# A change to a kernel

A Trainium2 kernel in raw Bass. Each change is traced through the code before it is run; then its result is given, and at the end why.

## The inputs

From the reference program:

~~~python
D_MODEL = 1024
BATCH = 1
SEQ = 512
DEPTH = 2
GRID_W = 64
CTX_LEN = 256
EPS = 1e-6
N_BRANCH = 4
BR_W = 512
CONV_K = 31
RET_HEADS = 4
RET_DIM = BR_W // RET_HEADS
MLSTM_HEADS = 4
MLSTM_DIM = BR_W // MLSTM_HEADS
MLSTM_CONV_K = 3
MLSTM_GATES = 4 * MLSTM_HEADS
ATTN_HEADS = 8
ATTN_KV_HEADS = 2
ATTN_DIM = BR_W // ATTN_HEADS
WINDOW = 128
BLOCK = 128
CHUNK = 128
ROPE_BASE = 10000.0
NEG_INIT = -1e30
PEER_HEADS = 8
PEER_KEYS = 128
PEER_EXPERTS = PEER_KEYS * PEER_KEYS
PEER_QDIM = 256
PEER_TOPK = 16
PEER_TOKENS = 128
CONV_IN = 2 * BR_W
RET_IN = 4 * BR_W
MLSTM_IN = 4 * BR_W + MLSTM_GATES
ATTN_IN = ATTN_HEADS * ATTN_DIM + 2 * ATTN_KV_HEADS * ATTN_DIM
GATE_IN = N_BRANCH * D_MODEL
IN_SPLITS = (CONV_IN, RET_IN, MLSTM_IN, ATTN_IN, GATE_IN)
P_IN = CONV_IN + RET_IN + MLSTM_IN + ATTN_IN + GATE_IN
kernel_name = "hybrid_gated_dit_peer_block"
~~~

The reference program's inputs, by name, type and shape:

~~~text
x: float32 [1, 512, 1024]
c: float32 [1, 1024]
ctx: float32 [1, 256, 1024]
c_ctx: float32 [1024]
mod_w: float32 [2, 1024, 6144]
mod_b: float32 [2, 6144]
norm1_g: float32 [2, 1024]
norm2_g: float32 [2, 1024]
w_in: float32 [2, 1024, 10000]
conv_w: float32 [2, 31, 512]
conv_b: float32 [2, 512]
conv_ln_g: float32 [2, 512]
conv_ln_b: float32 [2, 512]
ret_decay: float32 [2, 2, 4]
mlstm_conv_w: float32 [2, 3, 1024]
mlstm_conv_b: float32 [2, 1024]
mlstm_gate_b: float32 [2, 4, 4]
attn_sink: float32 [2, 8]
w_branch: float32 [2, 4, 512, 1024]
w_out: float32 [2, 1024, 1024]
peer_wq: float32 [2, 1024, 2048]
peer_keys: float32 [2, 2, 128, 128]
peer_u: float32 [2, 16384, 1024]
peer_v: float32 [2, 16384, 1024]
final_g: float32 [1024]
~~~

## The kernel

This version passes the check below. Parts that the changes do not touch are left out, as marked.

~~~python
from contextlib import ExitStack
from typing import NamedTuple
import numpy as np
import concourse.bass as bass
from concourse import mybir
P = 128
D = 1024
KD = D // P
CTX, LAT = 256, 512
TOK = CTX + LAT
NB = TOK // P
CB = CTX // P
DEPTH = 2
GRID_W = 64
BR = 512
BB = BR // P
# ... lines 17 to 23 left out
SLOTS = HEADS * TOPK
FINAL_AFTER = SLOTS + SLOTS // 4
NSCORE = 2 * HEADS * KEYS
# ... lines 27 to 32 left out
W = 256
WIDE = 2 * W
QK = KD // 2
# ... lines 36 to 60 left out
C1, L1 = Pass("c1", 1, 0, CTX, False), Pass("l1", 1, CTX, LAT, True)
PASSES = (C0, L0, C1, L1)
def blocks_of(p):
    return list(range(p.t0 // P, (p.t0 + p.n) // P))
# ... lines 65 to 69 left out
    nb = p.n // P
    return [d for d in range(2) if p.t0 or c != (0 if d == 0 else nb - 1)]
def next_dirs(p, c):
    nb = p.n // P
    return [d for d in range(2) if p.t0 == 0 or c != (nb - 1 if d == 0 else 0)]
def chunk_at(p, d, n):
    nb = p.n // P
# ... lines 77 to 88 left out
    buffer, before = {}, {}
# ... lines 90 to 109 left out
LEAD = 12
CONST = {}
def const_table():
    parts, at = [], 0
# ... lines 114 to 125 left out
        first = (d % (2 * nf)) < nf
# ... lines 127 to 157 left out
WOVEN = ("c0", "l1")
def woven(p):
# ... lines 160 to 168 stand in the diff
        s += [f"ret{h}"] * (h == 0 or not late(p)) + [f"rets{h}"]
    s += ["rows", "mlss0", "mls1", "mlss1", "attn"] + ["conv"] * late(p)
    return s + ([f"{x}{f}" for f in range(len(halves_of(p))) for x in ("merge", "out", "query")] if p.out else [])
STAGES = [("mod", "mod")] + [(s, p.name) for p in PASSES for s in pass_stages(p)] + [("final", "final")]
class Flow:
    def __init__(self, nc, ctx, known):
        self.nc, self.ctx, self.known = nc, ctx, known
        self.sems, self.count, self.marks = {}, {}, {}
# ... lines 177 to 181 left out
    def done(self, ins, sem, step=None, by=1):
        ins.then_inc(self.sem(sem), by)
        self.count[sem] += by
        if step is not None:
            self.marks[step] = (sem, self.count[sem])
        return ins
    def at(self, *step):
        sem, value = self.known[step] if self.known else ("first_building", 1)
        return self.sem(sem), value
    def mark(self, step, sem):
        self.sem(sem)
        self.marks[step] = (sem, self.count[sem])
def alternate(a, b, each=1):
    live = [a, b]
    while live:
        for g in list(live):
            for _ in range(each if g is b else 1):
                try:
                    cost = next(g)
# ... lines 201 to 206 left out
    for cost in a:
# ... lines 208 to 215 left out
def first(g, n):
    for _ in range(n):
        yield next(g)
# ... lines 219 to 225 stand in the diff
        for e in range(4):
            order.append(("quad", g, e))
# ... lines 228 to 232 left out
def late_units(p):
    part, taps = iter([(x, e) for x in merge_parts(p, 0)[0] for e in range(2)]), iter([("taps", h, x) for h in range(2) for x in range(8)])
# ... lines 235 to 238 left out
    order = [("conv", "conv_g", 0), ("conv", "conv_a", 0)] + merged(1) + some(2)
    order += [("conv", "conv_g", 1)] + some(2) + [("conv", "conv_a", 1)] + some(2)
    for _ in range(5):
# ... lines 242 to 245 left out
def merge_parts(p, f):
    every = [(j, i) for j in range(D // WIDE) for i in range(4)]
    if woven(p) and f == 0:
        return [x for x in every if x[1] < 3], [x for x in every if x[1] == 3]
# ... lines 250 to 255 stand in the diff
    return [(0, x) for x in range(4 if p.t0 == 0 else 0, 8)] + [(1, x) for x in range(8)]
def build(nc, ins, out, known):
    ctx = ExitStack()
    with ctx:
        fl = Flow(nc, ctx, known)
        at = fl.at
        SIZE = 53100
        arena = ctx.enter_context(nc.sbuf_tensor("arena", [P, SIZE], F32))
# ... lines 264 to 281 left out
        MA = take(SIZE - top[0])
# ... lines 283 to 312 left out
        def rows4(a, b):
            return a.rearrange("p (b t) -> p b t", b=b)
# ... lines 315 to 333 left out
        def HTk(p):
            return HT[:, 0:KD * p.n].rearrange("p (k t) -> p k t", k=KD)
# ... lines 336 to 342 left out
        def conv_work(p):
            if late(p):
                cp, sg = lay(4 * BB * LAT + KD * W + D, BB * (p.n + TAPS - 1), 2 * p.n)
                return rows4(cp, BB), rows4(sg, 2), rows4(cp[:, 0:BB * p.n], BB), sg[:, 0:p.n]
            if p.t0:
                cp, sg = lay(5 * D, BB * (p.n + TAPS - 1), 2 * p.n)
                sq, rs = lay(5 * D + BB * (p.n + TAPS - 1) + 2 * p.n, BB * p.n, p.n)
                return rows4(cp, BB), rows4(sg, 2), rows4(sq, BB), rs
            cp, sg, sq, rs = lay(MAN - (BB * (p.n + TAPS - 1) + 7 * p.n), BB * (p.n + TAPS - 1), 2 * p.n, BB * p.n, p.n)
            return rows4(cp, BB), rows4(sg, 2), rows4(sq, BB), rs
# ... lines 353 to 383 left out
        def mls_work(p, h=0):
            nb = p.n // P
            base = 3 * BB * LAT if p.out else 0
            if woven(p):
                early = 2 * p.n, 2 * p.n, nb * 2 * E1, nb * 2 * E1, nb * 2 * P, p.n, p.n, p.n, p.n, p.n, KD * P
# ... lines 389 to 410 left out
        def attn_work(p):
# ... lines 412 to 419 left out
            return dict(K=k, Kb=rows4(k, NB), V=rows4(v_, NB), raw=rows4(s_[:, 0:2 * p.n], 2),
                        S=s_.rearrange("p (s g n) -> p s g n", s=2, g=2), PT=pt.rearrange("p (g j i) -> p g j i", g=2, j=5),
                        diag=dg.rearrange("p (s g i) -> p s g i", s=2, g=2))
# ... lines 423 to 428 stand in the diff
            return ga, sc2, sh2, g2
        H2T = HT.rearrange("p (k f t) -> p k f t", k=KD, f=2)[:, :, 0, :]
        def query_pair(n):
            return ACC[:, 2 * n:2 * n + 2, :].rearrange("p k t -> p (k t)") if n < KD // 2 else \
                H2[:, (n - KD // 2) // 2, (n % 2) * WIDE:(n % 2 + 1) * WIDE]
# ... lines 434 to 441 left out
        def peer_work(call):
# ... lines 443 to 450 left out
            return dict(dots=dots, act=ac, w=w_, ws=WSP.rearrange("p (g x) -> p g x", g=4),
                        idxu=[iu.bitcast(U32)[:, x * SLOTS:(x + 1) * SLOTS] for x in range(2)],
                        idxt=[it.bitcast(U32)[:, x * SLOTS:(x + 1) * SLOTS] for x in range(IDX_RING)],
                        gate=[gt[:, x * SLOTS:(x + 1) * SLOTS] for x in range(2)],
# ... lines 455 to 457 left out
                        sif=rows4(sif, 16), cand=cand, cand2=cand2, cv=rows4(cv, HEADS), cif=ci.bitcast(U32),
                        ci=rows4(ci.bitcast(U32), HEADS), cu=i2.bitcast(U32), cf=cf, i1=i1, i2=i2,
                        ce=rows4(ce, HEADS), csum=cs)
# ... lines 461 to 466 stand in the diff
        def plan(name, parts):
# ... lines 468 to 479 left out
        def plan_gate(l, pn, f, j, i):
            plan_wide(("gate", pn, f, j, i), w_in[l], C_GATE + i * D + j * WIDE)
# ... lines 482 to 495 left out
        for p in PASSES:
            l, pn = p.l, p.name
            v = w_view(w_in[l], KD)
# ... lines 499 to 504 stand in the diff
                        plan((tag, pn, h), cols(conv_cols[tag] + h * W))
# ... lines 506 to 527 left out
            for f in range(len(halves_of(p))):
                parts = merge_parts(p, f)
                if late(p) and f == 0:
                    for what, *n in late_units(p):
                        if what == "conv":
                            plan((n[0], pn, n[1]), cols(conv_cols[n[0]] + n[1] * W))
                        if what == "merge":
                            (j, i), e = n
                            (plan_gate if e == 0 else plan_branch)(l, pn, f, j, i)
# ... lines 537 to 543 stand in the diff
                for g in range(HEADS // 2):
                    plan_wide(("wq", pn, f, g), ins["peer_wq"][l], g * WIDE)
        SLOT = {name: n for n, (name, _) in enumerate(PLAN)}
# ... lines 547 to 554 left out
        class Thread:
# ... lines 556 to 564 left out
            def stage(self, s):
                self.finish()
                self.part(s[1])
                n = STAGES.index(s)
                self.stg = s
                for other in ENG if n else ():
                    self.eng.wait_ge(*at("end", other, STAGES[n - 1]))
            def step(self, *step):
                fl.count[self.sem] += 1
                if step:
                    fl.marks[step] = (self.sem, fl.count[self.sem])
                return fl.sem(self.sem), 1
            def latest(self, but=0):
                return fl.sem(self.sem), fl.count[self.sem] - but
        def side_by_side(win, main, side, steps, share, costs=None):
            each = known[("cost", win)] if known else []
            total, past, given = sum(each) or 1.0, 0.0, 0
            for n, cost in enumerate(main):
                if costs is not None:
                    costs.append(cost)
                past += each[n] if each else 0.0
                while given < min(steps, int(steps * past / (total * share))) if each else False:
                    next(side)
                    given += 1
            for _ in range(steps - given):
                next(side)
# ... lines 591 to 593 left out
        def bank_of(name):
            return banks[banks_of[name]]
        @block.tensor
        def _(eng):
            mn, pr = Thread(eng, "tensor"), Thread(eng, "tensor")
            md = Thread(eng, "tensor")
            mm = nc.tensor.matmul
            def turn(dst, src, eye):
                return nc.tensor.transpose(dst, src, eye)
            def bank(name, ring=None):
                if ring is None:
                    x = taken["next"] % taken["banks"]
                    taken["next"] = x + 1
                else:
                    x = BESIDE[ring][taken[ring] % len(BESIDE[ring])]
                    taken[ring] += 1
                banks_of[name] = x
                if x in last_in:
                    eng.wait_ge(*at("read", last_in[x]))
                last_in[x] = name
                return banks[x]
# ... lines 615 to 620 left out
            def weight_wide(name):
                n = SLOT[name]
                eng.wait_ge(*at("loaded", name))
                return WRr[:, n % RING, :].rearrange("p (k n) -> p k n", k=QK)
            def used(name):
                fl.mark(("used", name), mn.sem)
# ... lines 627 to 667 left out
            def mod_group(th, l, g):
                b = bank(("mod", l, g), None if (l, g) in MOD_NOW else "mod")
                for half in range(KD // MOD_K):
# ... lines 671 to 678 left out
                    fl.mark(("used", name), th.sem)
                fl.mark(("full", ("mod", l, g)), th.sem)
# ... lines 681 to 684 left out
            def norm(p):
                mn.stage(("norm", p.name))
                if p is C0:
                    for _ in range(p.n // P + 1):
                        yield 0.1
                    return
                yield from norm_blocks(p, 0, token_parts(p)[0][1] // P)
            def norm_blocks(p, x0, x1):
                _, xn, _ = norm_work()
                for x in range(x0, x1):
                    t = blocks_of(p)[x]
                    for half in range(2):
                        b = bank(("xT", p.name, t, half))
                        eng.wait_ge(*at("xn", p.name, t))
                        for k in range(4):
                            kk = half * 4 + k
                            i = turn(b[:, k * P:(k + 1) * P], xn[:, x % 2, kk * P:(kk + 1) * P], ident)
                        i.then_inc(*mn.step("full", ("xT", p.name, t, half)))
                    yield 2.2
                yield 0.1
            def conv(p):
                mn.stage(("conv", p.name))
                yield from conv_part(p, 0)
            def conv_part(p, part):
                lo, hi = token_parts(p)[part]
                for h in range(2):
                    for tag in ("conv_g", "conv_a"):
                        for m in range(2):
                            w = weight((tag, p.name, h))
                            b = bank((tag, p.name, 2 * h + m, part))
                            for k in range(KD):
                                if k == KD // 2:
                                    yield (hi - lo) / 512 * 3.45
                                i = mm(b[:, 0:hi - lo], w[:, k, m * P:(m + 1) * P], HTk(p)[:, k, lo:hi], start=(k == 0), stop=(k == KD - 1))
                            i.then_inc(*mn.step("full", (tag, p.name, 2 * h + m, part)))
# ... lines 720 to 728 stand in the diff
                for half in range(2):
                    eng.wait_ge(*at("read", ("xT", p.name, blocks_of(p)[-1], half)))
                yield from conv_part(p, 1)
# ... lines 732 to 747 left out
            def conv_end(p):
                _, _, sq, _ = conv_work(p)
                for what, src in (("mean", YS(p, 0)), ("var", sq)):
# ... lines 751 to 754 left out
                    i.then_inc(*mn.step("full", ("conv", what, p.name)))
# ... lines 756 to 949 left out
            def attn_mix(p):
# ... lines 951 to 953 left out
                ring = ("attn" if p.t0 else "attn_c") if woven(p) else None
# ... lines 955 to 976 left out
                    fl.mark(("full", ("as", pn, t, f, 0)), mn.sem)
# ... lines 978 to 1023 left out
                        fl.mark(("probs_back", pn) + seq[x - 1], mn.sem)
                    yield 5.2 if p.t0 else 2.6
# ... lines 1026 to 1053 stand in the diff
                        b = bank(("branch", pn, f, j, i_, q), ring)
                        for m in range(2):
                            for k in range(BB):
                                i = mm(b[:, m * W:(m + 1) * W], w[:, k, (2 * q + m) * P:(2 * q + m + 1) * P], YS(p, i_)[:, k, half],
                                       start=(k == 0), stop=(k == BB - 1))
                        i.then_inc(*mn.step("full", ("branch", pn, f, j, i_, q)))
# ... lines 1060 to 1062 left out
            def outp(p, f):
                mn.stage((f"out{f}", p.name))
                pn = p.name
                def transposed(x, t):
                    for half in range(2):
# ... lines 1068 to 1072 left out
                        i.then_inc(*mn.step("full", ("hT", pn, t, half)))
# ... lines 1074 to 1134 left out
                nc.tensor.transpose(banks[5][:, at_col:at_col + P], src, ident).then_inc(*th.step("full", name))
# ... lines 1136 to 1164 left out
            def mixer(p):
                yield from norm(p)
                yield from normed(p)
# ... lines 1168 to 1205 left out
            costs = []
# ... lines 1207 to 1210 left out
            side, costs = peer(PC0), []
# ... lines 1212 to 1216 left out
            side, costs = peer(PL0), []
            side_by_side("t0", tail(L0, 1), side, ROUTE + SLOTS, 1.0, costs)
            fl.marks[("cost", "t0")] = costs
# ... lines 1220 to 1229 stand in the diff
            pr.part("peer2")
            share_banks(len(banks))
            for _ in rest(L1):
                pass
            share_banks(BANKS)
            side, costs = peer(PL1), []
# ... lines 1236 to 1242 left out
        def _(eng):
# ... lines 1244 to 1251 left out
                v.tensor_tensor(raw, b[:, 0:p.n], const(sin), ALU.mult).then_inc(*mn.step("read", (tag + "_rot", p.name, m)))
# ... lines 1253 to 1286 left out
            def norm(p):
                mn.stage(("norm", p.name))
                l, pn = p.l, p.name
                if p is C0:
                    for x in range(p.n // P):
                        scaled_shifted(p, x)
                        yield 0
                    yield 0
                    return
                if p.t0 == 0:
                    eng.wait_ge(*at("layer", l))
                    for s in range(2):
                        v.scalar_tensor_tensor(SC1[:, s * KD:(s + 1) * KD], SC1[:, s * KD:(s + 1) * KD], 1.0,
                                               par("n1g"), ALU.add, ALU.mult).then_inc(*mn.step())
                    fl.mark(("sc1", l), mn.sem)
                    decays(l)
                yield from norm_blocks(p, 0, token_parts(p)[0][1] // P)
# ... lines 1304 to 1309 left out
            def row_scaled(p, x):
# ... lines 1311 to 1316 left out
                if x >= 2:
                    eng.wait_ge(*at("full", ("xT", pn, t - 2, 1)))
                v.tensor_scalar(xn[:, x % 2, :], norm_rows(p, x), RSB[:, t:t + 1], None, ALU.mult).then_inc(*mn.step("xn", pn, t))
            def scaled_shifted(p, x):
                pn, t, s = p.name, blocks_of(p)[x], 0 if p.t0 else 1
                eng.wait_ge(*at("full", ("xT", pn, t, 1)))
                b = bank_of(("xT", pn, t, 1))
                for k in range(4):
                    kk = 4 + k
                    v.tensor_scalar(HTk(p)[:, kk, x * P:(x + 1) * P], b[:, k * P:(k + 1) * P],
                                    SC1[:, s * KD + kk:s * KD + kk + 1], SH1[:, s * KD + kk:s * KD + kk + 1],
                                    ALU.mult, ALU.add).then_inc(*mn.step("read", ("xT", pn, t, 1)))
            def norm_blocks(p, x0, x1):
                for x in range(x0, x1 + 1):
                    if x < x1:
                        row_scaled(p, x)
                    if x > x0:
                        scaled_shifted(p, x - 1)
                    yield 0
            def conv(p):
                mn.stage(("conv", p.name))
# ... lines 1338 to 1346 stand in the diff
                yield from convolved(p)
            def conv_part(p, part):
                pn, (lo, hi) = p.name, token_parts(p)[part]
                cp, sg, _, _ = conv_work(p)
                o = TAPS // 2
                for h in range(2):
                    for tag in ("conv_g", "conv_a"):
                        for m in range(2):
                            yield 0
                            if tag == "conv_a":
                                eng.wait_ge(*at("conv_sg", pn, h, m, part))
                                eng.wait_ge(*at("full", (tag, pn, 2 * h + m, part)))
                                b = bank_of((tag, pn, 2 * h + m, part))
                                v.tensor_tensor(cp[:, 2 * h + m, o + lo:o + hi], b[:, 0:hi - lo], sg[:, m, lo:hi], ALU.mult)\
                                    .then_inc(*mn.step("read", (tag, pn, 2 * h + m, part)))
                                fl.mark(("conv_glu", pn, h, part), mn.sem)
                            if h == 1 and tag == "conv_g" and hi == p.n and p is C0:
                                conv_taps(p, 0, m)
                            yield 0
# ... lines 1366 to 1419 left out
                    v.tensor_tensor(y[:, m, :], y[:, m, :], b[:, 0:p.n], ALU.subtract).then_inc(*mn.step("read", ("conv", "mean", pn)))
# ... lines 1421 to 1531 left out
                        fl.mark(("read", ("rB", pn, h, c)), mn.sem)
# ... lines 1533 to 1556 left out
                fl.mark(("used", ("mgate", pn, 0)), mn.sem)
# ... lines 1558 to 1562 left out
                v.tensor_scalar(F_[0:64, :], b[64:128, 0:p.n], GB[64:128, 1:2], None, ALU.add).then_inc(*mn.step("read", ("mgate", pn)))
# ... lines 1564 to 1711 left out
                            fl.mark(("read", ("mAB", pn, h, d, c, x)), mn.sem)
# ... lines 1713 to 1768 left out
            def attn_mix(p):
# ... lines 1770 to 1807 left out
                    v.tensor_reduce(MX[:, c], A["S"][:, x % 2, :, 0:n + 1], AX, ALU.max).then_inc(*mn.step())
# ... lines 1809 to 1819 left out
            def merge(p, f):
                mn.stage((f"merge{f}", p.name))
                yield from merge_part(p, f, merge_parts(p, f)[-1])
# ... lines 1823 to 1835 stand in the diff
                            v.scalar_tensor_tensor(g, g, 1.0, b[:, :], ALU.add, ALU.mult).then_inc(*mn.step("read", ("branch", pn, f, j, i_, q)))
                            eng.wait_ge(*mn.latest())
                            v.tensor_tensor(acc, acc, g, ALU.add).then_inc(*mn.step())
                        fl.mark(("gs_free", pn, f, j, i_, q), mn.sem)
# ... lines 1840 to 1954 left out
                fl.mark(("read", ("idxT", it)), r.sem)
            def gates(r, G, it):
# ... lines 1957 to 1961 left out
                v.tensor_tensor(G["gate"][it % 2].rearrange("p (h k) -> p h k", h=HEADS), G["ce"],
                                G["csum"].unsqueeze(2).to_broadcast([P, HEADS, TOPK]), ALU.mult).then_inc(*r.step())
# ... lines 1964 to 2076 left out
            def mixer(p):
                yield from norm(p)
                yield from normed(p)
# ... lines 2080 to 2120 left out
            for _ in side:
                pass
            pr.part("peer1")
            side = peer(PL0)
# ... lines 2125 to 2132 stand in the diff
            for _ in rest(L1):
                pass
# ... lines 2135 to 2155 left out
        def _(eng):
            mn, pr = Thread(eng, "scalar"), Thread(eng, "scalar")
            act = nc.scalar.activation
            def dma(dst, src, sem, step=None):
                fl.done(eng.dma_start(dst, src), sem, step, by=16)
# ... lines 2161 to 2180 left out
            def norm(p):
                mn.stage(("norm", p.name))
                if p is C0:
                    for x in range(p.n // P):
                        scaled_shifted(p, x)
                        yield 0
                    yield 0
                    return
                if p.t0 == 0:
                    decays(p.l)
                yield from norm_blocks(p, 0, token_parts(p)[0][1] // P)
            def decays(l):
                eng.wait_ge(*at("rabs", l))
                act(T8[1], T8[0], ACT.Exp, scale=-1.0).then_inc(*mn.step())
# ... lines 2195 to 2197 left out
                for d in range(2):
                    act(KDEC[:, 4 * d:4 * d + 4], LG[:, 4 * d:4 * d + 4], ACT.Exp,
                        scale=const("coldown" if d == 0 else "colup")).then_inc(*mn.step())
                    act(QDEC[:, 4 * d:4 * d + 4], LG[:, 4 * d:4 * d + 4], ACT.Exp,
                        scale=const("colup1" if d == 0 else "coldown1")).then_inc(*mn.step())
                act(CDEC, LG, ACT.Exp, scale=float(P)).then_inc(*mn.step())
# ... lines 2204 to 2209 left out
            def scaled_shifted(p, x):
                pn, t, s = p.name, blocks_of(p)[x], 0 if p.t0 else 1
                eng.wait_ge(*at("full", ("xT", pn, t, 0)))
                b = bank_of(("xT", pn, t, 0))
                eng.wait_ge(*at("sc1", p.l))
                for k in range(4):
                    act(HTk(p)[:, k, x * P:(x + 1) * P], b[:, k * P:(k + 1) * P], ACT.Identity,
                        bias=SH1[:, s * KD + k:s * KD + k + 1], scale=SC1[:, s * KD + k:s * KD + k + 1])\
                        .then_inc(*mn.step("read", ("xT", pn, t, 0)))
            def norm_blocks(p, x0, x1):
                for x in range(x0, x1 + 1):
                    if x < x1:
                        row_size(p, x)
                    if x > x0:
                        scaled_shifted(p, x - 1)
                    yield 0
# ... lines 2226 to 2234 stand in the diff
                yield from convolved(p)
            def conv_part(p, part):
                pn, (lo, hi) = p.name, token_parts(p)[part]
                _, sg, _, _ = conv_work(p)
                for h in range(2):
                    for tag in ("conv_g", "conv_a"):
                        for m in range(2):
                            yield 0
                            if tag == "conv_g":
                                if h:
                                    eng.wait_ge(*at("conv_glu", pn, 0, part))
                                eng.wait_ge(*at("full", (tag, pn, 2 * h + m, part)))
                                b = bank_of((tag, pn, 2 * h + m, part))
                                act(sg[:, m, lo:hi], b[:, 0:hi - lo], ACT.Sigmoid).then_inc(*mn.step("conv_sg", pn, h, m, part))
                                fl.mark(("read", (tag, pn, 2 * h + m, part)), mn.sem)
                            yield 0
# ... lines 2251 to 2266 left out
                                fl.mark(("read", (tag, pn, 2 * h + m)), mn.sem)
# ... lines 2268 to 2287 left out
                fl.mark(("read", ("conv", "var", pn)), mn.sem)
# ... lines 2289 to 2293 left out
            def ret(p, h):
# ... lines 2295 to 2297 left out
                for tag in ("rk", "rv", "rq"):
# ... lines 2299 to 2303 left out
                    elif tag == "rk" or p.out:
                        scale = float(P) ** -0.5 if tag == "rk" else 1.0
# ... lines 2306 to 2317 left out
                            fl.mark(("read", (tag, pn, c)), mn.sem)
# ... lines 2319 to 2328 left out
                        fl.mark(("read", ("rg", pn, 2 * h + m)), mn.sem)
# ... lines 2330 to 2352 left out
                        fl.mark(("read", ("rS", pn, h, c)), mn.sem)
# ... lines 2354 to 2370 left out
                        fl.mark(("read", ("rA", pn, h, c)), mn.sem)
# ... lines 2372 to 2380 left out
                        fl.mark(("read", ("ryT", pn, h, c)), mn.sem)
# ... lines 2382 to 2401 left out
            def mls(p, h):
# ... lines 2403 to 2413 left out
                    fl.mark(("read", (tag, pn, c)), mn.sem)
                def gated(tag, m):
# ... lines 2416 to 2438 left out
                        fl.mark(("read", ("mo", pn, 2 * h + m)), mn.sem)
# ... lines 2440 to 2510 left out
                fl.mark(("read", ("ak", pn, 0)), mn.sem)
# ... lines 2512 to 2537 left out
                        fl.mark(("read", ("aq", pn, c)), mn.sem)
# ... lines 2539 to 2544 left out
            def attn_mix(p):
# ... lines 2546 to 2571 left out
                for x in range(len(seq) + 2):
                    if x >= 2:
                        moved(x - 2, *seq[x - 2])
                    if 1 <= x <= len(seq):
# ... lines 2576 to 2578 left out
                        for g in range(AKV):
                            act(A["diag"][:, s, g, :], ident, ACT.Copy, scale=RC[:, 2 * s + g:2 * s + g + 1]).then_inc(*mn.step())
# ... lines 2581 to 2595 left out
                    if p.t0 == 0 and x == len(seq) + 1:
                        eng.wait_ge(*at("attn_kept", p.l))
                        eng.wait_ge(*mn.latest())
                        eng.sem_inc(*mn.step())
                    yield 0
# ... lines 2601 to 2610 stand in the diff
                        if past is not None:
                            eng.wait_ge(*at("gs_free", pn, f, *past, q))
                        eng.wait_ge(*at("full", ("gate", pn, f, j, i_, "pair", q)))
                        b = bank_of(("gate", pn, f, j, i_, "pair", q))
                        act(GS[:, q, :], b[:, :], ACT.Tanh, scale=0.5).then_inc(*mn.step("gsig", pn, f, j, i_, q))
                        fl.mark(("read", ("gate", pn, f, j, i_, "pair", q)), mn.sem)
# ... lines 2617 to 2620 left out
            def outp(p, f):
# ... lines 2622 to 2651 left out
                eng.sem_inc(*mn.step())
# ... lines 2653 to 2672 left out
                    fl.mark(("read", ("score", pn, t, g)), mn.sem)
# ... lines 2674 to 2695 left out
                    fl.mark(("read", ("wT", it)), pr.sem)
# ... lines 2697 to 2752 left out
            def mixer(p):
                yield from norm(p)
                yield from normed(p)
# ... lines 2756 to 2798 left out
            pr.part("peer1")
            side = peer(PL0)
# ... lines 2801 to 2808 stand in the diff
            for _ in rest(L1):
                pass
# ... lines 2811 to 2828 left out
        def _(eng):
            fl.done(nc.gpsimd.memset(EPSC, EPS), "eps_set", ("eps",))
            fl.done(nc.gpsimd.memset(GB, 0.0), "gb_zero", ("gb_zero",))
            def dma(dst, src, sem, step=None):
                fl.done(eng.dma_start(dst, src), sem, step, by=16)
# ... lines 2834 to 2843 left out
            for n in range(len(LATER_PLAN)):
                if n >= LATER_RING:
                    eng.wait_ge(*at("used", LATER_PLAN[n - LATER_RING]))
# ... lines 2847 to 2854 left out
            def gathers(call):
# ... lines 2856 to 2869 left out
                for it in range(call.first, last + 2):
# ... lines 2871 to 2873 left out
                    for n in range(SLOTS):
                        if it == call.first + 1 and call is not PC0 and n == 4:
# ... lines 2876 to 2879 left out
                            eng.sem_inc(fl.sem("gathers_allowed"), 1)
                        if it <= last:
                            gather("u", it, n)
                        if it > call.first:
                            if n == 0:
                                eng.wait_ge(*at("idxt", it - 1))
                                eng.sem_inc(fl.sem("gathers_allowed"), 1)
# ... lines 2887 to 2890 left out
        def _(eng):
            def dma(dst, src, sem, step=None, slow=False):
                fl.done(eng.dma_start(dst, src, allow_slow_non_contiguous=slow), sem, step, by=16)
# ... lines 2894 to 2919 left out
            def rows_in(p):
# ... lines 2921 to 2923 left out
                    eng.wait_ge(*at("end", e, before(p)))
# ... lines 2925 to 2931 stand in the diff
                        eng.wait_ge(*at("xn", p.name, t - 2))
# ... lines 2933 to 2950 left out
            for n, (name, parts) in enumerate(PLAN):
                if n < MODS:
                    if n >= MOD_RING:
                        eng.wait_ge(*at("used", PLAN[n - MOD_RING][0]))
# ... lines 2955 to 2958 left out
                if n >= MODS + RING:
                    eng.wait_ge(*at("used", PLAN[n - RING][0]))
                elif n >= MODS + RING // 2:
                    eng.wait_ge(*at("used", PLAN[0][0]))
                for dst, src in parts:
                    dma(dst(WRr[:, n % RING, :]), src, f"weights_loaded{n % RING}")
# ... lines 2965 to 2970 stand in the diff
                eng.wait_ge(*at("end", e, ("query1", "l1")))
            scores_left("l1", 2)
# ... lines 2973 to 2987 left out
def program(nc, ins, out, known):
    scratch = {"x_rows": nc.dram_tensor("x_rows", (NB, P, D), F32).ap(),
               "h2_rows": nc.dram_tensor("h2_rows", (10, P, D), F32).ap(),
               "score_rows": nc.dram_tensor("score_rows", (10, P, NSCORE), F32).ap(),
# ... lines 2992 to 2997 stand in the diff
    def chan(a):
# ... lines 2999 to 3013 left out
def kernel(**inputs):
# ... lines 3015 to 3018 left out
    for _ in range(2):
        nc = bacc.Bacc("TRN2", target_bir_lowering=False, num_devices=1)
        ins = {k: nc.dram_tensor(f"in_{k}", a.shape, F32, kind="ExternalInput").ap() for k, a in arrays.items()}
# ... lines 3022 to 3025 left out
~~~

## The check

Each version is built for the chip and then run in the instruction-level simulator with its race detector on. The run must end, and the outputs must be finite and agree with the reference within bounds. A version can fail by a data race, a semaphore race, a deadlock, NaN or inf, wrong values, a read of memory that it has not written, or a refusal by the build. The simulator fills memory that was never written with NaN and refuses most reads of bytes that still belong to an earlier tile. The race detector takes semaphore waits and drains, with what follows from them, as order. Queue order serves between TensorE's matmuls and transposes, except in the row-tile case below; on another engine it does not order a compute instruction's write after an earlier compute instruction's read, whatever the distance. It also counts as data races, when nothing orders them, two engines on one PSUM bank and 32-partition quadrant, reads included; two matmuls from different row tiles of one tiling mode into one bank and quadrant; and two Pool instructions in which different Q7 cores both read or both write the same 16 partitions, the cores being counted from each operand's start partition. A wait on an engine's compute instruction covers its earlier compute instructions. Most reads of SBUF or PSUM bytes last written under another tensor's name are refused, padding included.

## Change 1, to the kernel above

~~~diff
--- before.py
+++ after.py
@@ -160,9 +160,12 @@
     return p.name in WOVEN
 def late(p):
     return p.name == "l0"
+def gates_early(p, f):
+    return p.name == "l1" and f == 0
 def pass_stages(p):
     if woven(p):
         s = ["norm", "conv", "ret0", "rets0", "rets1", "mlss0", "mlss1", "attn"]
+        s[1:1] = ["gates"] * gates_early(p, 0)
         return s + [f"{x}{f}" for f in range(len(halves_of(p))) for x in ("merge", "out", "query")]
     s = ["norm"]
     for h in range(2):
@@ -219,7 +222,7 @@
 def units(p):
     nb, rotated = p.n // P, 1 if p.t0 else 0
     return dict(ret=12 + nb + 4 * rotated, scan=2 * nb + 4, mls=13 + nb, rows=2 + ROWS_LATER + nb, attn_in=9 + nb + 5 * rotated,
-                attn_mix=4 * nb + 2, merge=36)
+                attn_mix=4 * nb + 2, merge=12 if gates_early(p, 0) else 36)
 def query_units(p, f):
     order = []
     for g in range(HEADS // 2):
@@ -250,6 +253,8 @@
     if late(p) and f == 0:
         return [x for x in every if x[1]], [x for x in every if x[1] == 0]
     return [every]
+def merge_order(p, f):
+    return [x for part in merge_parts(p, f) for x in part]
 def first_branch(p, f):
     return 1 if late(p) and f == 0 else 0
 def tap_parts(p):
@@ -423,6 +428,12 @@
         ACC, H2, XO = lay(4 * BB * LAT, KD * W, 2 * D, 2 * D)
         ACC, H2, XO = rows4(ACC, KD), rows4(H2, 2), rows4(XO, 2)
         GS = rows4(H2[:, 0, :], 2)
+        GS_RING = rows4(MA[:, 4 * BB * LAT + KD * W:4 * BB * LAT + KD * W + 2 * D], 4)
+        GATES_OUT = rows4(MA[:, 5 * D:7 * D], 4)
+        def gate_slot(p, f, j, i_, q):
+            if not gates_early(p, f):
+                return GS[:, q, :]
+            return GS_RING[:, merge_order(p, f).index((j, i_)) % 2 * 2 + q, :]
         ODD = MA[:, 0:4 * BB * LAT].rearrange("p (c f t) -> p c f t", c=16, f=2)
         def out_work():
             ga, sc2, sh2, g2 = (ODD[:, 4 * x:4 * x + 4, 0, :] for x in range(4))
@@ -461,6 +472,7 @@
         w_in = ins["w_in"]
         modr, xd, h2d, scd = ins["mod_rows"], ins["x_rows"], ins["h2_rows"], ins["score_rows"]
         retd, mlsd, attd, m0d = ins["ret_state"], ins["mls_state"], ins["attn_kv"], None
+        gated = ins["gate_rows"]
         def w_view(a, k):
             return a.rearrange("(k p) n -> p k n", p=P)
         PLAN = []
@@ -499,6 +511,9 @@
             def cols(c0):
                 return whole(v[:, :, c0:c0 + W])
             conv_cols = {"conv_g": C_CONV_G, "conv_a": C_CONV_A}
+            if gates_early(p, 0):
+                for j, i in merge_order(p, 0):
+                    plan_gate(l, pn, 0, j, i)
             if woven(p):
                 for h in range(2):
                     for tag in ("conv_g", "conv_a"):
@@ -537,7 +552,8 @@
                     parts = parts[1:]
                 for part in parts:
                     for j, i in part:
-                        plan_gate(l, pn, f, j, i)
+                        if not gates_early(p, f):
+                            plan_gate(l, pn, f, j, i)
                         plan_branch(l, pn, f, j, i)
                 for j in range(D // WIDE):
                     plan_wide(("out", pn, f, j), ins["w_out"][l], j * WIDE)
@@ -720,9 +736,18 @@
                             if m == 1:
                                 used((tag, p.name, h))
                             yield (hi - lo) / 512 * 3.45
+            def early(p):
+                mn.stage(("norm", p.name))
+                yield from norm_blocks(p, 0, 2)
+                mn.stage(("gates", p.name))
+                for j, i_ in merge_order(p, 0):
+                    yield from gate_products(p, 0, j, i_)
             def opening(p):
-                yield from norm(p)
-                yield from conv(p)
+                mn.stage(("conv", p.name))
+                yield from norm_blocks(p, 2, 3)
+                for half in range(2):
+                    eng.wait_ge(*at("read", ("xT", p.name, blocks_of(p)[2], half)))
+                yield from conv_part(p, 0)
             def rest(p):
                 eng.wait_ge(*at("end", "vector", "peer1"))
                 yield from norm_blocks(p, p.n // P - 1, p.n // P)
@@ -1026,28 +1051,32 @@
             def merge(p, f):
                 mn.stage((f"merge{f}", p.name))
                 yield from merge_part(p, f, merge_parts(p, f)[-1])
+            def gate_products(p, f, j, i_, ring=None):
+                pn, half = p.name, slice(f * W, (f + 1) * W)
+                b = {}
+                for e in range(2):
+                    name = ("gate", pn, f, j, i_, e)
+                    w = weight_wide(name)
+                    for q in range(2):
+                        if e == 0:
+                            b[q] = bank(("gate", pn, f, j, i_, "pair", q), ring)
+                        for m in range(2):
+                            for k in range(QK):
+                                i = mm(b[q][:, m * W:(m + 1) * W], w[:, k, (2 * q + m) * P:(2 * q + m + 1) * P],
+                                       HTk(p)[:, e * QK + k, half], start=(e == m == k == 0), stop=(e == m == 1 and k == QK - 1))
+                        if e:
+                            i.then_inc(*mn.step("full", ("gate", pn, f, j, i_, "pair", q)))
+                        elif q:
+                            i.then_inc(*mn.step())
+                        if q:
+                            used(name)
+                        yield 3.6
             def merge_part(p, f, part):
                 pn, half = p.name, slice(f * W, (f + 1) * W)
                 ring = "merge" if woven(p) and f == 0 and part[0][1] == 0 else None
                 for j, i_ in part:
-                    b = {}
-                    for e in range(2):
-                        name = ("gate", pn, f, j, i_, e)
-                        w = weight_wide(name)
-                        for q in range(2):
-                            if e == 0:
-                                b[q] = bank(("gate", pn, f, j, i_, "pair", q), ring)
-                            for m in range(2):
-                                for k in range(QK):
-                                    i = mm(b[q][:, m * W:(m + 1) * W], w[:, k, (2 * q + m) * P:(2 * q + m + 1) * P],
-                                           HTk(p)[:, e * QK + k, half], start=(e == m == k == 0), stop=(e == m == 1 and k == QK - 1))
-                            if e:
-                                i.then_inc(*mn.step("full", ("gate", pn, f, j, i_, "pair", q)))
-                            elif q:
-                                i.then_inc(*mn.step())
-                            if q:
-                                used(name)
-                            yield 3.6
+                    if not gates_early(p, f):
+                        yield from gate_products(p, f, j, i_, ring)
                     name = ("branch", pn, f, j, i_)
                     w = weight_wide(name)
                     for q in range(2):
@@ -1220,10 +1249,17 @@
             for _ in first(side, LEAD):
                 pass
             costs = []
-            side_by_side("c1", mixer(C1), side, 3 * SLOTS - LEAD, 1.0, costs)
+            side_by_side("c1", mixer(C1), side, 2 * SLOTS - LEAD, 1.0, costs)
             fl.marks[("cost", "c1")] = costs
+            for _ in first(side, LEAD):
+                pass
             costs = []
-            side_by_side("o1", opening(L1), side, SLOTS, 1.0, costs)
+            side_by_side("g1", early(L1), side, SLOTS - LEAD, 1.0, costs)
+            fl.marks[("cost", "g1")] = costs
+            for _ in first(side, LEAD):
+                pass
+            costs = []
+            side_by_side("o1", opening(L1), side, SLOTS - LEAD, 1.0, costs)
             fl.marks[("cost", "o1")] = costs
             for _ in side:
                 pass
@@ -1338,9 +1374,19 @@
                 v.memset(conv_work(p)[0], 0.0).then_inc(*mn.step())
                 eng.wait_ge(*mn.latest())
                 yield from conv_part(p, 0)
+            def early(p):
+                mn.stage(("norm", p.name))
+                yield from norm_blocks(p, 0, 2)
+                mn.stage(("gates", p.name))
+                for _ in merge_order(p, 0):
+                    for _ in range(4):
+                        yield 0
             def opening(p):
-                yield from norm(p)
-                yield from conv(p)
+                mn.stage(("conv", p.name))
+                v.memset(conv_work(p)[0], 0.0).then_inc(*mn.step())
+                eng.wait_ge(*mn.latest())
+                yield from norm_blocks(p, 2, 3)
+                yield from conv_part(p, 0)
             def rest(p):
                 yield from norm_blocks(p, p.n // P - 1, p.n // P)
                 yield from conv_part(p, 1)
@@ -1823,13 +1869,13 @@
             def merge_part(p, f, part):
                 pn = p.name
                 for j, i_ in part:
-                    for _ in range(4):
+                    for _ in range(0 if gates_early(p, f) else 4):
                         yield 0
                     for q in range(2):
                         eng.wait_ge(*at("gsig", pn, f, j, i_, q))
                         eng.wait_ge(*at("full", ("branch", pn, f, j, i_, q)))
                         b = bank_of(("branch", pn, f, j, i_, q))
-                        acc, g = query_pair(2 * j + q), GS[:, q, :]
+                        acc, g = query_pair(2 * j + q), gate_slot(p, f, j, i_, q)
                         if i_ == first_branch(p, f):
                             v.scalar_tensor_tensor(acc, g, 1.0, b[:, :], ALU.add, ALU.mult).then_inc(*mn.step("read", ("branch", pn, f, j, i_, q)))
                         else:
@@ -2125,8 +2171,13 @@
             side_by_side("t0", tail(L0, 1), side, ROUTE + SLOTS, 1.0)
             for _ in first(side, LEAD):
                 pass
-            side_by_side("c1", mixer(C1), side, 3 * SLOTS - LEAD, 1.0)
-            side_by_side("o1", opening(L1), side, SLOTS, 1.0)
+            side_by_side("c1", mixer(C1), side, 2 * SLOTS - LEAD, 1.0)
+            for _ in first(side, LEAD):
+                pass
+            side_by_side("g1", early(L1), side, SLOTS - LEAD, 1.0)
+            for _ in first(side, LEAD):
+                pass
+            side_by_side("o1", opening(L1), side, SLOTS - LEAD, 1.0)
             for _ in side:
                 pass
             pr.part("peer2")
@@ -2226,9 +2277,33 @@
             def conv(p):
                 mn.stage(("conv", p.name))
                 yield from conv_part(p, 0)
+            def early(p):
+                mn.stage(("norm", p.name))
+                yield from norm_blocks(p, 0, 2)
+                mn.stage(("gates", p.name))
+                pn = p.name
+                for a, (j, i_) in enumerate(merge_order(p, 0)):
+                    yield 0
+                    yield 0
+                    for q in range(2):
+                        n = 2 * a + q
+                        if n >= 4:
+                            eng.wait_ge(*at("gates_kept", n - 4))
+                        eng.wait_ge(*at("full", ("gate", pn, 0, j, i_, "pair", q)))
+                        b = bank_of(("gate", pn, 0, j, i_, "pair", q))
+                        act(GATES_OUT[:, n % 4, :], b[:, :], ACT.Tanh, scale=0.5)\
+                            .then_inc(*mn.step("read", ("gate", pn, 0, j, i_, "pair", q)))
+                        eng.wait_ge(*mn.latest())
+                        dma(gated[a, q], GATES_OUT[:, n % 4, :], f"gates_kept{n % 4}", ("gates_kept", n))
+                        yield 0
+                for x in range(4):
+                    eng.wait_ge(*at("gates_kept", n - x))
+                eng.wait_ge(*mn.latest())
+                eng.sem_inc(*mn.step())
             def opening(p):
-                yield from norm(p)
-                yield from conv(p)
+                mn.stage(("conv", p.name))
+                yield from norm_blocks(p, 2, 3)
+                yield from conv_part(p, 0)
             def rest(p):
                 yield from norm_blocks(p, p.n // P - 1, p.n // P)
                 yield from conv_part(p, 1)
@@ -2601,10 +2676,26 @@
             def merge(p, f):
                 mn.stage((f"merge{f}", p.name))
                 yield from merge_part(p, f, merge_parts(p, f)[-1])
+            def gates_back(p, a, q):
+                order = merge_order(p, 0)
+                if a >= len(order):
+                    return
+                if a >= 2:
+                    eng.wait_ge(*at("gs_free", p.name, 0, *order[a - 2], q))
+                dma(gate_slot(p, 0, *order[a], q), gated[a, q], f"gates_back{a % 2 * 2 + q}", ("gsig", p.name, 0, *order[a], q))
             def merge_part(p, f, part):
                 pn = p.name
                 past = None
                 for j, i_ in part:
+                    if gates_early(p, f):
+                        a = merge_order(p, f).index((j, i_))
+                        for q in range(2):
+                            if a == 0 and q == 0:
+                                for x in range(2):
+                                    gates_back(p, 0, x)
+                            gates_back(p, a + 1, q)
+                            yield 0
+                        continue
                     yield 0
                     yield 0
                     for q in range(2):
@@ -2801,8 +2892,13 @@
             side_by_side("t0", tail(L0, 1), side, ROUTE + SLOTS, 1.0)
             for _ in first(side, LEAD):
                 pass
-            side_by_side("c1", mixer(C1), side, 3 * SLOTS - LEAD, 1.0)
-            side_by_side("o1", opening(L1), side, SLOTS, 1.0)
+            side_by_side("c1", mixer(C1), side, 2 * SLOTS - LEAD, 1.0)
+            for _ in first(side, LEAD):
+                pass
+            side_by_side("g1", early(L1), side, SLOTS - LEAD, 1.0)
+            for _ in first(side, LEAD):
+                pass
+            side_by_side("o1", opening(L1), side, SLOTS - LEAD, 1.0)
             for _ in side:
                 pass
             pr.part("peer2")
@@ -2925,7 +3021,10 @@
                 scores_left(before(p)[1], 1)
                 if p.t0 == 0:
                     layer_vectors(p.l)
-                for x, t in enumerate(blocks_of(p)):
+                x_rows_in(p, range(2 if gates_early(p, 0) else p.n // P))
+            def x_rows_in(p, xs):
+                for x in xs:
+                    t = blocks_of(p)[x]
                     if p.l:
                         eng.wait_ge(*at("x_stored", t))
                     if x >= 2:
@@ -2965,6 +3064,8 @@
                 fl.mark(("loaded", name), f"weights_loaded{n % RING}")
                 if name in starts:
                     rows_in(starts[name])
+                if name == ("conv_a", "l1", 1):
+                    x_rows_in(L1, (2, 3))
                 if name[0] == "out" and name[3:] == ((1, 1) if name[2] == 0 else (0, 0)):
                     out_rows([p for p in PASSES if p.name == name[1]][0], name[2])
             for e in ENG:
@@ -2992,6 +3093,7 @@
                "ret_state": nc.dram_tensor("ret_state", (DEPTH, 2, 2, P, W), F32).ap(),
                "mls_state": nc.dram_tensor("mls_state", (DEPTH, 2, 2, P, 2 * E1), F32).ap(),
                "attn_kv": nc.dram_tensor("attn_kv", (DEPTH, P, 2 * CTX), F32).ap(),
+               "gate_rows": nc.dram_tensor("gate_rows", (8, 2, P, WIDE), F32).ap(),
                "mod_rows": nc.dram_tensor("mod_rows", (DEPTH, 2, 6 * D), F32).ap()}
     return build(nc, {**ins, **scratch}, out, known)
 def _arrays(i):
~~~

### Trace

1. Hunks in order.
 - `gates_early` is true for l1, f=0 only; l1 stages become norm, gates, conv, ...
 - `units` merge goes from 36 to 12 for l1; `merge_order` flattens the merge parts.
 - Views: `GS_RING` (MA 10240..12288), `GATES_OUT` (MA 5120..7168), `gate_slot`; the DRAM name `gated`.
 - PLAN: l1's f=0 gate weights move ahead of its conv weights.
 - TensorE: `early`, a new `opening`, `gate_products` factored out, windows c1/g1/o1.
 - VectorE: matching generators; merge reads `gate_slot`.
 - ScalarE: tanh into `GATES_OUT`, DMA out on `gates_kept0..3`, DMA back on `gates_back0..3`.
 - Sync: x rows 0,1 in `rows_in`, rows 2,3 after `("conv_a","l1",1)`.
 - `gate_rows` (8, 2, P, 512) in DRAM.

2. Order and shapes. `merge_parts(L1,0)` gives i<3 then i==3, so the order is (0,0),(0,1),(0,2),(1,0),(1,1),(1,2),(0,3),(1,3): 8 items, 2 q, matching `gate_rows`. Each row is 128x512 fp32, the size of one `GATES_OUT` slot and of one PSUM bank. The indices fit.

3. Do the three engines yield equally in g1 and o1, given that costs are indexed by yield? In `early`, `norm_blocks(0,2)` yields 3 on each engine. TensorE then yields 4 per item, VectorE 4, ScalarE 2+2. All total 35. In `opening`, `norm_blocks(2,3)` yields 2 on each, and `conv_part` 16 on each. The peer steps are LEAD + (2S-LEAD) + LEAD + (S-LEAD) + LEAD + (S-LEAD) = 4S, as LEAD + (3S-LEAD) + S was before. The interleaving stays aligned.

4. Merge units: the first part holds 6 items. The old 36 is 6 per item (4 gate, 2 branch); the new 12 is 2 per item. ScalarE's new loop yields once per q, hence 12; VectorE loses 4 per item. These agree.

5. Are HT blocks 0,1 ready when the gates read them? f=0 reads tokens 0..255, which are blocks 0 and 1. `mn.stage(("gates", p.name))` waits for the end of norm on the other engines, so both halves of `scaled_shifted` for x=0,1 are covered. Block 2 is written later, in the conv stage, to other columns. TensorE then waits on `("read", ("xT", ..., blocks_of(p)[2], half))` for both halves before `conv_part(p,0)`, whose range already ended with that block. That replaces the lost stage wait.

6. PSUM in `gate_products`: two banks per item, each with one `start` at e=m=k=0. The m=1 columns have their bits cleared by that start and overwrite, which is how the Trainium skill describes a zero region. The reader is the tanh, marked `("read", ... "pair", q)`; `bank` waits for `read` of the bank's last tenant. ScalarE alone reads these banks. Closed.

7. `GATES_OUT` slots. n=0..3 need no wait; n=4 waits for kept 0, and n=15 for kept 11. Between the act and the DMA stands `eng.wait_ge(*mn.latest())`. Each `gates_kept` semaphore has one DMA in flight: n's DMA follows the wait for n-4, so values go 16, 32, 48, 64 without mixing. After the loop n=15 and the waits cover 15, 14, 13, 12; then `sem_inc` puts that into ScalarE's end of gates.

8. The conv buffer `cp` for L1 starts at 5D = 5120, the first byte of `GATES_OUT`. Could the memset overtake the DMA reads? VectorE's `mn.stage(("conv", ...))` waits for ScalarE's end of gates, which follows the four completions. The base of 5D leaves norm's buffers below it, and `GATES_OUT` (2048 words) lies inside `cp` (4 x 542 = 2168), a range the old `opening` already used beside the same peer. No overlap is left unordered.

9. Reads back. At a=0 ScalarE loads items 0 and 1 into slots 0..3. At a=1 it loads item 2 into slots 0,1 after `gs_free` of item 0; at a=6 item 7 after `gs_free` of item 5; at a=7 `gates_back` returns. VectorE uses item a at slot a%2*2+q and waits on `gsig`, now the DMA's full 16. A second DMA on the same `gates_back` semaphore is issued only after `gs_free`, which follows the first one's wait. Each DRAM row was written and waited for before the stage ended. Can ScalarE and VectorE wait on each other? ScalarE at item 1 needs VectorE's item 0, which needs only loads issued at ScalarE's item 0 and a branch product. The chain always goes back one item.

10. `GS_RING` covers both rows of H2; `GS` covered the first. `acc = query_pair(2*j+q)` has n<=3, hence ACC, 8192..10240. H2 row 1 (11264..12288) is newly live during part 0, which can run beside attention. `conv_work` at that offset is for `late`, l0 only. The offsets in `attn_work` are left out, so an overlap can be neither shown nor excluded. Later stages use H2 after the end of VectorE's merge, whose `gsig` waits cover every DMA.

11. Sync queue. In l1's plan, 16 gate halves come first, then conv_g0, conv_a0, conv_g1, conv_a1 at relative 19. The `rest` pass reads all four conv weights a second time, so the passing ring holds at least 4 and conv_a1 waits at most on gate 15, used in `early`. Rows 2,3 then wait on `xn` of blocks 0,1, also made in `early`. So, as far as these waits go, `opening`, which needs row 2, is served. Rows 0,1 hang on `starts`, which is left out. If its key stood behind the gates a cycle would exist, but no printed line puts it there.

12. New instructions: Tanh from PSUM to fp32 SBUF is legal on ScalarE, and its plain DMAs go through HWDGE. `gated` in `mls` is a local function and does not disturb `build`'s name. Eight more semaphores are taken; the total cannot be formed.

13. Weighing: every handoff that is printed closes. The riskiest new access is the write of `GATES_OUT` where `cp` is soon cleared, closed by the four `gates_kept` waits and the stage wait; the second half of `GS_RING` and the key of `starts` rest on lines left out. The forecast is a pass, with a race in H2 row 1 or a sync-queue deadlock as the residual risks.

Verdict before the run: it passes the check (chance of passing: 63 in 100).

### Result

The version passed the check. It also gave the right result on a Trainium2 chip.

## Why change 1 passed

A near version failed with a data race:

~~~text
RaceCondition: Single-core race (core 0)
READ(arena) without proper synchronization with prior op WRITE(arena) which is Activation instruction #922, but this READ is only synchronized with Activation instructions through #921.
Prior Instruction I-28533 : ACT Activation wait:S[c1_vector]>=2 out=[dt.float32@arena_set+12740:[[53100, 128], [1, 128]]] in=[dt.float32@bank4_set:[[512, 128], [1, 128]], dt.float32@arena_set+3684:[[53100, 128], [1, 1]], dt.float32@arena_set+3668:[[53100, 128], [1, 1]], 0] func=ActivationFunctionType.Identity  update:S[l1_scalar]++1
[cut]
~~~

From that version to this one:

~~~diff
--- before.py
+++ after.py
@@ -746,4 +746,6 @@
                 mn.stage(("conv", p.name))
                 yield from norm_blocks(p, 2, 3)
+                for half in range(2):
+                    eng.wait_ge(*at("read", ("xT", p.name, blocks_of(p)[2], half)))
                 yield from conv_part(p, 0)
             def rest(p):
~~~

The place most exposed is TensorE's `opening`. Previously `norm` ran first and `mn.stage(("conv", p.name))` then waited for the other engines' ends of norm before `conv_part`. Now `norm_blocks(p, 2, 3)` runs inside the conv stage, so no stage wait stands between the writing of block 2 of HT and the conv matmuls that read it.

The substitute is `eng.wait_ge(*at("read", ("xT", p.name, blocks_of(p)[2], half)))` for both halves. Each mark is set by the last of four `scaled_shifted` instructions: half 0 by ScalarE's Identity activations, half 1 by VectorE's `tensor_scalar`. A wait on an engine's compute instruction covers its earlier compute instructions, so all eight column groups are ordered.

The near version lacks only those lines. Its message names an Identity activation updating `S[l1_scalar]`, writing the arena from bank4, with a READ ordered only through #921 while #922 is needed. The printed part of the message does not name the reader; the lines that cure the race are TensorE waits directly before `conv_part`, whose matmuls read `HTk(p)[:, k, lo:hi]`.

The rule, from the checker as stated, is that only semaphore waits and drains, with what follows from them, order two engines. The Trainium skill's architecture page agrees that engines synchronize only through semaphores. Blocks 0 and 1 remain covered by `mn.stage(("gates", p.name))`.

The trace in hindsight. The forecast was right. Step 5 decided it: it names the wait on `blocks_of(p)[2]` for both halves and says it replaces the lost stage wait, which is what the near version's race shows. Step 13 instead named `GATES_OUT` under `cp` as the riskiest access.

Recounted: 35 yields, 4S peer steps, 2168 words of `cp` against 2048, and conv_a1 at relative 19 all hold.

Steps 10 and 11 left H2 row 1 beside attention and the key of `starts` to unprinted lines. The pass settles both for the checker, and the correct chip run agrees. Step 8's remark on norm's buffers also rests on left-out lines.

To carry over. When work that produces an operand moves past a stage boundary into the stage that consumes it, check that the consuming engine waits for the last write of every producing engine, each half separately.
